# A change to a kernel

A Trainium2 kernel in raw Bass. Each change is traced through the code before it is run; then its result is given, and at the end why.

## The inputs

From the reference program:

~~~python
D_MODEL = 1024
BATCH = 1
SEQ = 512
DEPTH = 2
DEC_BATCH = 1
DEC_SEQ = 1024
PAST_LEN = 128
HEAD_DIM = 64
A_HEADS = 8
A_KV_HEADS = 2
A_GROUP = A_HEADS // A_KV_HEADS
WINDOW = 128
BLOCK = 128
N_BUCKETS = 32
MAX_DIST = 128
B_HEADS = 4
B_NOPE = 64
B_ROPE = 32
B_V = 64
Q_RANK = 192
KV_RANK = 128
ROPE_THETA = 10000.0
Q_BLOCK = 128
C_HEADS = 4
GRID_W = 64
KH_MAX = 8
KW = 16
A_W = A_HEADS * HEAD_DIM
A_KV_W = A_KV_HEADS * HEAD_DIM
B_W = B_HEADS * B_V
C_W = C_HEADS * HEAD_DIM
MIX_W = A_W + B_W + C_W
IN_SIZES = (A_W, A_KV_W, A_KV_W, A_W,
            Q_RANK, KV_RANK, B_ROPE, B_W,
            C_W, C_W, C_W, C_W)
IN_W = sum(IN_SIZES)
DEEPNORM_ALPHA = (2 * DEPTH) ** 0.25
DEEPNORM_BETA = (8 * DEPTH) ** -0.25
LN_EPS = 1e-5
RMS_EPS = 1e-6
NEG = -1e30
kernel_name = 'hybrid_parallel_heads_encoder'
_drawn_inputs = setup_inputs
def setup_inputs(seed: int = 0) -> dict:
    key = jax.random.key(seed)
    ks = jax.random.split(key, 20)
    f32 = jnp.float32
    nrm = lambda k, shape: jax.random.normal(k, shape, dtype=f32)
    col_scale = jnp.concatenate([
        jnp.full((n,), DEEPNORM_BETA if i in (2, 10) else 1.0, dtype=f32)
        for i, n in enumerate(IN_SIZES)])
    return {
        'x_prompt': nrm(ks[0], (BATCH, SEQ, D_MODEL)),
        'x_sample': nrm(ks[1], (DEC_BATCH, DEC_SEQ, D_MODEL)),
        'ln_in_g': 1.0 + 0.02 * nrm(ks[2], (D_MODEL,)),
        'ln_in_b': 0.02 * nrm(ks[3], (D_MODEL,)),
        't5_table': 0.1 * nrm(ks[4], (N_BUCKETS, A_HEADS)),
        'w_in': nrm(ks[5], (DEPTH, D_MODEL, IN_W)) * (D_MODEL ** -0.5) * col_scale,
        'w_uq': nrm(ks[6], (DEPTH, Q_RANK, B_HEADS * (B_NOPE + B_ROPE))) * (Q_RANK ** -0.5),
        'q_norm_g': 1.0 + 0.02 * nrm(ks[7], (DEPTH, Q_RANK)),
        'kv_norm_g': 1.0 + 0.02 * nrm(ks[8], (DEPTH, KV_RANK)),
        'w_uk': nrm(ks[9], (DEPTH, KV_RANK, B_HEADS * B_NOPE)) * (KV_RANK ** -0.5),
        'w_uv': nrm(ks[10], (DEPTH, KV_RANK, B_HEADS * B_V)) * (KV_RANK ** -0.5) * DEEPNORM_BETA,
        'sink': 0.5 * nrm(ks[11], (DEPTH, A_HEADS)),
        'rpb': 0.1 * nrm(ks[12], (DEPTH, C_HEADS, 2 * KH_MAX - 1, 2 * KW - 1)),
        'w_out': nrm(ks[13], (DEPTH, MIX_W, D_MODEL)) * (MIX_W ** -0.5) * DEEPNORM_BETA,
        'ln_g': 1.0 + 0.02 * nrm(ks[14], (DEPTH, D_MODEL)),
        'ln_b': 0.02 * nrm(ks[15], (DEPTH, D_MODEL)),
    }
def setup_inputs(seed=0):
    import zlib
    import numpy as np
    out = dict(_drawn_inputs(seed))
    spreads = {}
    factors = {'ln_in_g': 2.79,
     'ln_in_b': 2.975,
     't5_table': 8.0,
     'w_uq': 7.892,
     'q_norm_g': 8.0,
     'kv_norm_g': 8.0,
     'w_uk': 8.0,
     'w_uv': 6.987,
     'sink': 64.0,
     'rpb': 8.0,
     'w_out': 3.045}
    for name, (base, spread) in spreads.items():
        noise = np.random.default_rng([zlib.crc32(name.encode()), seed]).standard_normal(out[name].shape)
        drawn = base * np.exp(spread * noise) if base else spread * noise
        out[name] = __import__('jax').numpy.asarray(drawn.astype(out[name].dtype))
    for name, factor in factors.items():
        out[name] = (out[name] * factor).astype(out[name].dtype)
    return out
~~~

## The kernel

This version passes the check below. Parts that the changes do not touch are left out, as marked.

~~~python
from contextlib import ExitStack
import numpy as np
import concourse.bass as bass
from concourse import mybir
F32 = mybir.dt.float32
F32R = mybir.dt.float32r
BF16 = mybir.dt.bfloat16
ALU = mybir.AluOpType
ACT = mybir.ActivationFunctionType
AX = mybir.AxisListType
P = 128
DM = 1024
KC = DM // P
DEPTH = 2
SEQ_LEN = (512, 1024, 512, 1024)
RUNS = len(SEQ_LEN)
NTILES = tuple(n // P for n in SEQ_LEN)
TMAX = max(SEQ_LEN)
# ... lines 19 to 23 left out
A_HEADS, A_KV = 8, 2
WINDOW, N_BUCKETS, MAX_DIST = 128, 32, 128
B_HEADS, NOPE, ROPE, Q_RANK, KV_RANK = 4, 64, 32, 192, 128
BD = NOPE + ROPE
# ... lines 28 to 36 left out
UW = 256
# ... lines 38 to 48 left out
TOEP_OFF = (0, -8, -16)
TOEP_ROWS, TOEP_COLS = 23, 64
class Numbered:
    def __init__(self, keys):
        self.number = {k: i + 1 for i, k in enumerate(keys)}
        self.total = len(self.number)
    def __getitem__(self, key):
        return self.number[key]
# ... lines 57 to 63 left out
        if key[0] not in ("S", "PT"):
# ... lines 65 to 72 left out
def b_units(s):
    return [("B", qt, h) for qt in range(NTILES[s]) for h in range(B_HEADS)]
PHASES = ("AC", "B")
def ac_units(s):
    return a_units(s) + c_units(s)
def units_of(phase, s):
    return {"AC": ac_units, "B": b_units}[phase](s)
def key_tiles(u, s):
    if u[0] == "A":
        return min(u[1] + 2, NTILES[s]) - max(u[1] - 1, 0)
    if u[0] == "C":
        return 2 if NTILES[s] == 4 else 3
    return NTILES[s]
def halves_of(u, s):
    n = key_tiles(u, s)
    return [range(c, min(c + 4, n)) for c in range(0, n, 4)]
def halves_in_order(ph, s):
    U = units_of(ph, s)
    return [(u, hf) for j in range(0, len(U), 2) for hf in range(len(halves_of(U[j], s))) for u in U[j:j + 2]]
# ... lines 92 to 96 left out
def latent_order(s):
    NT = NTILES[s]
    return [x for t in range(NT + 2) for x in (("latT", t), ("bq", t - 2)) if 0 <= x[1] < NT]
def out_order(s):
    NT = NTILES[s]
    return [(u, t) for u in range(2) for t in range(NT)] + [(u, t + 2 - u) for t in range(NT + 1) for u in (2, 3)
                                                            if 0 <= t + 2 - u < NT]
# ... lines 104 to 133 stand in the diff
    (x_in, ln_in_g, ln_in_b, t5_table, w_in, w_uq, q_norm_g, kv_norm_g, w_uk, w_uv, sink, rpb,
     w_out, ln_g, ln_b, c_ident, c_onehot, c_pen, c_mask, c_cos, c_sin) = ins
    t5row = nc.dram_tensor("t5row", (A_HEADS, 512), F32, kind="Internal").ap()
    rpb_pad = nc.dram_tensor("rpb_pad", (DEPTH, C_HEADS, TOEP_ROWS, TOEP_COLS), F32, kind="Internal").ap()
    rpb_col = nc.dram_tensor("rpb_col", (DEPTH, C_HEADS, 3, 16, TOEP_ROWS, 32), F32, kind="Internal").ap()
# ... lines 139 to 141 left out
    def sb(name, shape, dt=F32, stack=None):
        return (stack or ctx).enter_context(nc.sbuf_tensor(name, shape, dt))
    def sem(name):
        return ctx.enter_context(nc.semaphore(name))
    with ctx:
# ... lines 147 to 159 left out
        w_stage = sb("w_stage", [P, 2, KC // 2, UW])
        cos = sb("cos", [P, NTMAX, 16])
        sin = sb("sin", [P, NTMAX, 16])
        biasA0 = sb("biasA0", [P, 2, 384])
        nsink = sb("nsink", [P, DEPTH * A_HEADS])
        sink_in = sb("sink_in", [P, DEPTH * A_HEADS])
        nmax = sb("nmax", [P, STAT_COLS])
        psums = sb("psums", [P, STAT_COLS])
        rinv = sb("rinv", [P, STAT_COLS])
# ... lines 169 to 177 left out
            x_hi = sb("x_hi", [P, KC, TMAX], F32R, st)
            x_lo = sb("x_lo", [P, KC, TMAX], F32R, st)
            tanh_g = sb("tanh_g", [P, 2, 512], F32, st)
            rope_k = sb("rope_k", [P, 4, NTMAX, 16], F32, st)
# ... lines 182 to 187 stand in the diff
                biasC = sb("biasC", [P, 3, 384], F32, st2)
                vwin = sb("vwin", [P, 16, 256], F32, st2)
            with ExitStack() as st2:
                wuq_sb = sb("wuq_sb", [P, 2, B_HEADS * BD], F32, st2)
                wuk_sb = sb("wuk_sb", [P, 256], F32, st2)
                wuv_sb = sb("wuv_sb", [P, 256], F32, st2)
                gq0 = sb("gq0", [P, 1], F32, st2)
                gq1 = sb("gq1", [P, 1], F32, st2)
                gkv = sb("gkv", [P, 1], F32, st2)
                pB = sb("pB", [P, 3, TMAX], F32, st2)
                cqT0, cqT1 = pB[:, 0, :], pB[:, 1, :]
                ckvT = sb("ckvT", [P, TMAX], F32, st2)
                vB = sb("vB", [P, NTMAX, 256], F32, st2)
                qB_lo = sb("qB_lo", [P, B_HEADS, TMAX], F32R, st2)
                qtok = sb("qtok", [P, NTMAX, B_HEADS * BD], F32, st2)
                rope_q = sb("rope_q", [P, 2, 4, B_HEADS * 16], F32, st2)
        onehot, pen = qkC[0:N_BUCKETS, 0, 0:512], qkC[0:A_HEADS, 0, 512:1024]
        t5_sb = qkC[0:N_BUCKETS, 1, 0:A_HEADS]
# ... lines 206 to 212 stand in the diff
        bank = [psum[:, b, :] for b in range(8)]
        S_WIDE = [(0, 1), (2, 3)]
        uses = BankUses()
        mm = [0]
# ... lines 217 to 219 left out
        for s, NT in enumerate(NTILES):
# ... lines 221 to 223 left out
            for u in IN_UNITS:
# ... lines 225 to 227 left out
                else:
                    order = feature_order(s, u)
                    for n, (c, j) in enumerate(order):
                        if u == "cg" and n == len(order) - 1:
                            for i, a in enumerate(ac_units(s)[:EARLY]):
                                uses.take(("S", s, a, 0), i % 4)
# ... lines 234 to 238 left out
            for ph in PHASES:
# ... lines 240 to 251 left out
                U = units_of(ph, s)
# ... lines 253 to 270 left out
        unit_index = {}
        half_list = [[x for ph in PHASES for x in halves(s, ph)] for s in range(RUNS)]
        for s in range(RUNS):
            half_index.update({(s, x): n for n, x in enumerate(half_list[s])})
            unit_index.update({(s, x): n % STAT_COLS for n, x in enumerate(x for ph in PHASES for x in units_of(ph, s))})
        def copied_by_act(s, u, hf):
            return half_index[s, (u, hf)] % 2 == 0
        all_units = [(s, u) for s in range(RUNS) for ph in PHASES for u in units_of(ph, s)]
        all_groups = [(s, ph, g) for s in range(RUNS) for ph in PHASES for g in range(len(units_of(ph, s)) // 4)]
        bank_full = [sem(f"bank{b}_full") for b in range(8)]
        bank_free = [sem(f"bank{b}_free") for b in range(8)]
        xin_loaded = [sem(f"xin{i}_loaded") for i in range(NTMAX)]
        w_loaded = [sem(f"w_half{i}_loaded") for i in range(2)]
        w_hi_done = [sem(f"w_half{i}_high") for i in range(2)]
        w_split = [sem(f"w_half{i}_split") for i in range(2)]
        lat_done = sem("lat_done")
        b_hi_done = sem("b_hi_done")
        x_hi_done = sem("x_hi_done")
        silu_done = sem("silu_done")
        bt_ms, bt_sqrt, bt_scaled = sem("bt_ms"), sem("bt_sqrt"), sem("bt_scaled")
        rope_k_done, rope_q_done = sem("rope_k_done"), sem("rope_q_done")
        sink_loaded, mask_loaded = sem("sink_loaded"), sem("mask_loaded")
# ... lines 293 to 304 stand in the diff
        ln_gain, ln_last, pre_gain, pre_gb = sem("ln_gain"), sem("ln_last"), sem("pre_gain"), sem("pre_gb")
        dve_step, pool_step = sem("dve_step"), sem("pool_step")
        pre_const, pre_t5, pre_rpb = sem("pre_const"), sem("pre_t5"), sem("pre_rpb")
        ident_loaded = sem("ident_loaded")
        pre_x = [sem(f"pre_x{n}") for n in range(12)]
        pre_mm, pre_neg, pre_scr = sem("pre_mm"), sem("pre_neg"), sem("pre_scr")
        pre_y = [sem(f"pre_y{c}") for c in range(4)]
        pre_yp = sem("pre_yp")
        pre_ln = [sem("pre_ln_" + n) for n in ("stat", "sqrt", "coef", "norm", "out")]
        pre_mem = sem("pre_mem")
        pre_pool, biasA0_loaded, rpb_spread = sem("pre_pool"), sem("biasA0_loaded"), sem("rpb_spread")
        probs_no = Numbered(all_units)
# ... lines 317 to 323 stand in the diff
        sink_no = Numbered([(s, u) for s in range(RUNS) for u in a_units(s)])
        biasC_no = Numbered([(s, u) for s in range(RUNS) for u in c_units(s)])
        ln_no = Numbered([(s, t) for s in range(RUNS) for t in range(NTILES[s])])
        qtok_no = lat_no = ln_no
        b_hi_no = Numbered([x for s in range(RUNS) for x in [("latT", s, t) for t in range(NTILES[s])] +
# ... lines 329 to 338 left out
        def last_gate(s):
            c, j = feature_order(s, "cg")[-1]
            return gate_no[s, "cg", c, j]
        def weight_parts(i, hf):
            u, k = UNITS[i], slice(4 * hf, 4 * hf + 4)
            hi, lo = w_hi[:, i % 2, k, :], w_lo[:, i % 2, k, :]
            if u not in HEADS_MIXED:
                w = P if u == "ak" else UW
                return [(w_stage[:, hf, :, 0:w], hi[:, :, 0:w], lo[:, :, 0:w])]
            src = w_stage[:, hf, :, :].rearrange("p k (g h n) -> p k g h n", g=2, h=2)
            hi, lo = (x.rearrange("p k (h g n) -> p k h g n", g=2, h=2) for x in (hi, lo))
            return [(src[:, :, :, j, :], hi[:, :, j, :, :], lo[:, :, j, :, :]) for j in range(2)]
        def split_low(eng, s, i, hf):
            eng.wait_ge(w_hi_done[hf], split_no[s, UNITS[i]])
            for src, hi, lo in weight_parts(i, hf):
                last = eng.tensor_tensor(lo, src, hi.bitcast(F32), ALU.subtract)
            last.then_inc(w_split[hf], 1)
        def wait_full(eng, key):
            b, n, _ = uses[key]
            eng.wait_ge(bank_full[b], n + 1)
            return bank[b]
# ... lines 360 to 371 left out
        def reversed_keys(ap, k0, n):
            return ap[:, 383 - k0:(383 - k0 - n) if k0 + n < 384 else None:-1]
# ... lines 374 to 396 left out
        def b_prelude(pe, s, NT, products):
# ... lines 398 to 421 left out
            for t in range(NT):
                pe.wait_ge(rope_q_done, qtok_no[s, t])
                ps = wait_free(pe, ("bqT", s, t))
                for h in range(B_HEADS):
                    last = nc.tensor.transpose(ps[0:BD, h * P:(h + 1) * P], qtok[:, t, h * BD:(h + 1) * BD], ident[:, :])
                last.then_inc(full(("bqT", s, t)), 1)
# ... lines 428 to 431 left out
        def _(pe):
            def products(key, out, part, pairs):
                for n, (w, x) in enumerate(pairs):
                    last = nc.tensor.matmul(out, w, x, start=(n == 0 and part != 1), stop=(n == len(pairs) - 1 and part != 0))
                if part != 0:
                    last.then_inc(full(key), 1)
            def transposes(s, kind, t):
                for hf in range(2):
                    key = (kind, s, t, hf)
                    ps = wait_free(pe, key)
                    for j in range(4):
                        c = 4 * hf + j
                        last = nc.tensor.transpose(ps[:, j * P:(j + 1) * P], x_place[t][:, c * P:(c + 1) * P], ident[:, :])
                    last.then_inc(full(key), 1)
# ... lines 446 to 470 left out
            def score(s, i, u):
                ring = 2 if dense_wide(u[0], s) else 4
                if i >= ring:
                    old = units_of("B" if u[0] == "B" else "AC", s)[i - ring]
                    if u[0] == "B":
                        pe.wait_ge(probs_done, probs_no[s, old])
                    else:
                        pe.wait_ge(score_done, score_no[s, old])
                if u[0] == "B":
                    _, qt, h = u
                    for c in range(SEQ_LEN[s] // 512):
                        ps = wait_free(pe, ("S", s, u, c))
                        qh, ql = qB_hi[0:BD, h, q_tile(qt)], qB_lo[0:BD, h, q_tile(qt)]
                        kh, kl = kB_hi[0:BD, h, 512 * c:512 * (c + 1)], kB_lo[h // 2][0:BD, h % 2, 512 * c:512 * (c + 1)]
                        products(("S", s, u, c), ps[:, :], None, [(qh, kh), (qh, kl), (ql, kh)])
                    return
                ps = wait_free(pe, ("S", s, u, 0))
                n = key_tiles(u, s) * P
                if u[0] == "A":
                    _, qt, kv, t = u
                    rows = slice(64 * kv, 64 * kv + 64)
                    k0 = max(qt - 1, 0) * P
                    w, x = qA[rows, t, q_tile(qt)], kA[rows, k0:k0 + n]
                else:
                    _, h, w_ = u
                    rb, b = divmod(w_, 4)
                    rows = slice(64 * (h % 2), 64 * (h % 2) + 64)
# ... lines 498 to 500 left out
                nc.tensor.matmul(ps[:, 0:n], w, x, start=True, stop=True).then_inc(full(("S", s, u, 0)), 1)
            def wait_copied(s, half):
                if copied_by_act(s, *half):
                    pe.wait_ge(pt_act, pt_act_no[s, half])
                else:
                    pe.wait_ge(pt_dve, pt_dve_no[s, half])
# ... lines 507 to 514 stand in the diff
                        wait_copied(s, half_list[s][before])
                    for c in halves_of(u, s)[hf]:
                        last = nc.tensor.transpose(ps[:, (c % 4) * P:(c % 4 + 1) * P], src[:, c * P:(c + 1) * P], ident[:, :])
                    last.then_inc(full(("PT", s, u, hf)), 1)
            def value_tile(s, u, c):
                if u[0] == "A":
                    _, qt, kv, t = u
                    return hT[:, max(qt - 1, 0) + c, H_AV + 64 * kv:H_AV + 64 * kv + 64]
                if u[0] == "C":
# ... lines 524 to 527 left out
            def values(s, ph, j):
                okey = ("O", s, ph, j // 2)
# ... lines 530 to 532 left out
                pair = units_of(ph, s)[2 * j:2 * j + 2]
                nk = key_tiles(pair[0], s)
                cols = slice(P * (j % 2), P * (j % 2) + P)
                for hf, chunks in enumerate(halves_of(pair[0], s)):
                    for u in pair:
                        wait_copied(s, (u, hf))
                    for c in chunks:
                        for k, u in enumerate(pair):
# ... lines 541 to 549 stand in the diff
                    last = nc.tensor.transpose(bank[b][:, 256 + P * m:256 + P * m + P], rinv_wide[:, P * m:P * m + P], ident[:, :])
                last.then_inc(bank_full[b], 1)
            for s, NT in enumerate(NTILES):
                def x_tiles(tiles):
# ... lines 554 to 570 left out
                def first_scores(n):
                    if n == len(feature_order(s, "cg")) - 1:
                        for u in ("aq1", "ak"):
                            wait_read(pe, last_use(s, u))
                        for i in range(EARLY):
# ... lines 576 to 585 left out
                for ph in PHASES:
                    U = units_of(ph, s)
# ... lines 588 to 604 left out
                for n, t in out_order(s):
# ... lines 606 to 610 left out
                    if n == 0:
                        pe.wait_ge(o_split, 2 * ln_no[s, t] - 1)
                    for h in range(2):
                        if n == 0 and h == 1:
                            pe.wait_ge(o_split, 2 * ln_no[s, t])
# ... lines 616 to 620 left out
        def _(act):
            def norm_rows(sems, buf, k):
                act.wait_ge(sems[2], k + 1)
                nc.scalar.activation(buf, buf, ACT.Identity, bias=ln_nm[:, k % 12:k % 12 + 1], scale=ln_rs[:, k % 12:k % 12 + 1]).then_inc(sems[3], 1)
            def norm_sqrt(sems, k):
                act.wait_ge(sems[0], k + 1)
                nc.scalar.activation(ln_sd[:, k % 12:k % 12 + 1], ln_mv[:, k % 12, 1:2], ACT.Sqrt, bias=eps[:, 0:1]).then_inc(sems[1], 1)
# ... lines 628 to 643 left out
            def exp_unit(s, i, u):
                n = key_tiles(u, s) * P
                j = unit_index[s, u]
                act.wait_ge(score_done, score_no[s, u])
                if u[0] == "B":
                    if i >= 3:
                        old = units_of("B", s)[i - 3]
                        wait_full(act, ("PT", s, old, len(halves_of(old, s)) - 1))
                    nc.scalar.activation(pB[:, i % 3, 0:n].rearrange("p (b n) -> p b n", n=512), b_scores(s, i), ACT.Exp, bias=nmax[:, j:j + 1], scale=-1.0,
                                         accum_out=psums[:, j:j + 1]).then_inc(probs_done, 1)
                else:
# ... lines 655 to 661 stand in the diff
                    ps = wait_full(act, ("PT", s, u, hf))
                    n = len(halves_of(u, s)[hf]) * P
                    nc.scalar.activation(pt_sb[:, half_index[s, (u, hf)] % 4, 0:n], ps[:, 0:n], ACT.Copy).then_inc(pt_act, 1)
            layer_ln = (ln_stat, ln_sqrt, ln_coef, ln_norm)
# ... lines 666 to 671 left out
            def split_high(s, i):
# ... lines 673 to 677 left out
                for hf in range(2):
                    pieces[hf] += weight_pieces(u, hf)
                    act.wait_ge(w_loaded[hf], 16 * pieces[hf])
                    for src, hi, _ in weight_parts(i, hf):
                        last = nc.scalar.activation(hi, src, ACT.Copy)
                    last.then_inc(w_hi_done[hf], 1)
            for s, NT in enumerate(NTILES):
# ... lines 685 to 698 left out
                for i, u in enumerate(IN_UNITS):
# ... lines 700 to 709 left out
                    if u in GATE_UNITS:
                        for c, j in feature_order(s, u):
# ... lines 712 to 717 left out
                            if g > 2:
                                act.wait_ge(silu_done, g - 2)
# ... lines 720 to 722 left out
                    elif u not in TOKEN_UNITS:
# ... lines 724 to 727 left out
                        for c, j in feature_order(s, u):
# ... lines 729 to 734 left out
                            src = ps
                            if u == "cq":
                                dst = dst.rearrange("p (w r x) -> p r w x", w=4, x=16)
                                src = ps.rearrange("p (r w x) -> p r w x", w=4, x=16)
                            nc.scalar.activation(dst, src, ACT.Copy, scale=scale).then_inc(free(key), 1)
# ... lines 740 to 750 left out
                for ph in PHASES:
                    U = units_of(ph, s)
# ... lines 753 to 777 left out
                    for i in range(len(U) + LAG_T):
                        if 0 <= i - LAG_T < len(U):
                            if dense_wide(ph, s):
                                for u in U[i // 2 * 2 - 2:i // 2 * 2]:
# ... lines 782 to 790 stand in the diff
                        k = slice(4 * h, 4 * h + 4)
                        nc.scalar.activation(x_hi[:, k, q_tile(t)], gT[:, k, q_tile(t)], ACT.Copy).then_inc(o_hi_done, 1)
                split_high(s, NU - 3)
                split_high(s, NU - 2)
# ... lines 795 to 799 left out
        def _(dve):
# ... lines 801 to 810 left out
            def norm_coef(sems, k):
                dve.wait_ge(sems[1], k + 1)
                link(nc.vector.reciprocal(ln_rs[:, k % 12:k % 12 + 1], ln_sd[:, k % 12:k % 12 + 1]))
                nc.vector.tensor_scalar(ln_nm[:, k % 12:k % 12 + 1], ln_mv[:, k % 12, 0:1], ln_rs[:, k % 12:k % 12 + 1], -1.0,
                                        ALU.mult, ALU.mult).then_inc(sems[2], 1)
            def norm_gain(norm, gain, buf, k, g):
                dve.wait_ge(norm, k + 1)
                nc.vector.tensor_tensor(buf, buf, g, ALU.mult).then_inc(gain, 1)
# ... lines 819 to 840 left out
            def low_part(s, t):
                for hf in range(2):
                    key = ("xT", s, t, hf)
                    dve.wait_ge(x_hi_done, xh_no[key])
                    c = slice(4 * hf, 4 * hf + 4)
                    nc.vector.tensor_tensor(x_lo[:, c, q_tile(t)], bank[uses[key][0]].rearrange("p (c n) -> p c n", c=4),
                                            x_hi[:, c, q_tile(t)].bitcast(F32), ALU.subtract).then_inc(free(key), 1)
            def bound_scores(s, i, u):
                n, j = key_tiles(u, s) * P, unit_index[s, u]
                if u[0] == "B":
                    for c in range(SEQ_LEN[s] // 512):
                        wait_full(dve, ("S", s, u, c))
                    nc.vector.tensor_reduce(nmax[:, j:j + 1], b_scores(s, i), AX.XY, ALU.min).then_inc(score_done, 1)
                    return
                ps = wait_full(dve, ("S", s, u, 0))
                if i >= P_SLOTS:
                    wait_full(dve, ("PT", s, units_of("AC", s)[i - P_SLOTS], 0))
                if u[0] == "A":
                    _, qt, kv, t = u
                    h = 4 * kv + t
# ... lines 861 to 872 stand in the diff
                if not copied_by_act(s, u, hf):
# ... lines 874 to 879 stand in the diff
                dve.wait_ge(probs_done, probs_no[s, u])
                nc.vector.reciprocal(rinv[:, j:j + 4], psums[:, j:j + 4]).then_inc(rinv_done, 1)
            def sub_tiles(ps, u, at):
                ap = ps[:, at:at + 256].rearrange("p (q n) -> p q n", q=2)
# ... lines 884 to 896 stand in the diff
                k, t = ln_no[s, NTILES[s] - 1] - 1, NTILES[s] - 1
                norm_coef((ln_stat, ln_sqrt, ln_coef), k)
                for back in (2, 1, 0):
                    norm_gain(ln_norm, ln_gain, z_place(t - back), k - back, qkC[:, 0, :])
            for s, NT in enumerate(NTILES):
# ... lines 902 to 908 left out
                if s == 0:
                    dve.wait_ge(pre_mm, 1)
                    nc.vector.scalar_tensor_tensor(out=t5_neg[:, :], in0=bank[3][0:A_HEADS, :], scalar=-1.0, in1=pen,
                                                   op0=ALU.mult, op1=ALU.add).then_inc(pre_neg, 1)
                    split_low(dve, s, 1, 1)
                    dve.wait_ge(pre_rpb, 16 * DEPTH * C_HEADS)
                    nc.vector.tensor_scalar(pad_neg[:, :, :], pad_sb, -1.0, None, ALU.mult).then_inc(pre_neg, 1)
                    dve.wait_ge(sink_loaded, 16 * DEPTH)
                    link(nc.vector.tensor_scalar(nsink[:, :], sink_in[:, :], -1.0, None, ALU.mult))
                for i, u in enumerate(IN_UNITS):
# ... lines 919 to 922 left out
                    if u in GATE_UNITS:
                        for c, j in feature_order(s, u):
# ... lines 925 to 934 left out
                            nc.vector.scalar_tensor_tensor(out=gate, in0=tanh_g[:, (g - 1) % 2, :], scalar=1.0, in1=gate,
                                                           op0=ALU.add, op1=ALU.mult).then_inc(silu_done, 1)
# ... lines 937 to 948 left out
                    if u == "tb":
# ... lines 950 to 952 left out
                        for t in range(NT):
                            for j, (c0, w) in enumerate(((0, Q_RANK), (BT_KV, KV_RANK))):
                                lat = hT[:, t, H_BT + c0:H_BT + c0 + w]
                                last = nc.vector.tensor_tensor_reduce(
# ... lines 957 to 960 left out
                        last.then_inc(bt_ms, 1)
                    if u == "tc":
# ... lines 963 to 970 left out
                        for t in range(NT):
                            for j, (c0, w) in enumerate(((0, Q_RANK), (BT_KV, KV_RANK))):
                                lat = hT[:, t, H_BT + c0:H_BT + c0 + w]
                                last = nc.vector.tensor_scalar(lat, lat, rms[:, 2, 2 * t + j:2 * t + j + 1], None, ALU.mult)
                        last.then_inc(bt_scaled, 1)
                for ph in PHASES:
                    U = units_of(ph, s)
                    if ph == "B":
                        for t in range(NT):
# ... lines 980 to 982 left out
                            src = bank[uses[key][0]][NOPE:BD, 3 * P:4 * P].unsqueeze(1).broadcast_to([ROPE, 2, P])
                            for k, lo in enumerate(kB_lo):
                                last = nc.vector.tensor_tensor(lo[NOPE:BD, :, q_tile(t)], src,
                                                               kB_hi[NOPE:BD, 2 * k:2 * k + 2, q_tile(t)].bitcast(F32), ALU.subtract)
                            last.then_inc(free(key), 1)
                        for h in range(B_HEADS):
                            for c in range(SEQ_LEN[s] // 512):
                                key = ("bk", s, h, c)
                                dve.wait_ge(b_hi_done, b_hi_no[key])
                                tok = slice(512 * c, 512 * (c + 1))
# ... lines 993 to 998 left out
                        for t in range(NT):
                            key = ("bqT", s, t)
                            dve.wait_ge(b_hi_done, b_hi_no[key])
                            nc.vector.tensor_tensor(qB_lo[0:BD, :, q_tile(t)],
# ... lines 1003 to 1023 stand in the diff
                        dve.wait_ge(o_hi_done, 2 * ln_no[s, t] - 1 + h)
                        nc.vector.tensor_tensor(x_lo[:, k, q_tile(t)], gT[:, k, q_tile(t)], x_hi[:, k, q_tile(t)].bitcast(F32),
                                                ALU.subtract).then_inc(o_split, 1)
                for n, t in out_order(s):
# ... lines 1028 to 1036 left out
                    nc.vector.scalar_tensor_tensor(out=z, in0=z, scalar=ALPHA, in1=ps[:, 0:UW], op0=ALU.mult,
# ... lines 1038 to 1047 left out
                if s == RUNS - 1:
                    norm_tail(s)
                    dve.wait_ge(ln_gain, ln_no[s, NT - 1])
                    last = z_place(NT - 1)
                    nc.vector.tensor_tensor(last, last, qkC[:, 1, :], ALU.add).then_inc(ln_last, 1)
        @block.gpsimd
        def _(pool):
# ... lines 1055 to 1075 left out
            def spread_rinv(s, ph, g):
                at = unit_index[s, units_of(ph, s)[4 * g]]
                pool.wait_ge(rinv_done, group_no[s, ph, g])
                if g:
                    wait_full(pool, ("O", s, ph, g - 1))
                nc.gpsimd.tensor_copy(rinv_wide[:, :].rearrange("p (u n) -> p u n", u=4),
                                      rinv[:, at:at + 4].unsqueeze(2).broadcast_to([P, 4, 64])).then_inc(rinv_spread, 1)
# ... lines 1083 to 1085 left out
            for s, NT in enumerate(NTILES):
# ... lines 1087 to 1100 left out
                U = units_of("AC", s)
                for hf in range(2):
                    pool.wait_ge(w_split[hf], split_no[s, "o0"])
                def sink_column(i):
                    _, _, kv, t = U[i]
# ... lines 1106 to 1112 stand in the diff
                    n = key_tiles(U[i], s) * P
                    slot = h // 2
                    first = len(a_units(s))
                    if i == first:
                        pool.wait_ge(mask_loaded, 16 * (s + 1))
                    if (i - first) % 8 == 0:
                        pool.wait_ge(toep_loaded[slot], 16 * (rb + 1 + tiles_of_runs(s) // 4))
                    if i >= first + 3:
# ... lines 1121 to 1139 stand in the diff
                bias_rows(s, range(NT - 1 if s == RUNS - 1 else NT - 3))
        @block.sync
        def _(sp):
            def spread(src, n):
                return bass.AP(src.tensor, src.offset, [[0, P], [1, n]])
            def load_input(n):
                src = x_in[0][0, n * P:(n + 1) * P, :] if n < 4 else x_in[1][0, (n - 4) * P:(n - 3) * P, :]
                sp.dma_start(pre_bufs[n], src).then_inc(pre_x[n], 16)
            wi = [w_in[l].rearrange("(k p) n -> p k n", p=P) for l in range(DEPTH)]
            wo = [w_out[l].rearrange("(k p) n -> p k n", p=P) for l in range(DEPTH)]
            def load_unit(s, i, hf):
# ... lines 1151 to 1153 left out
                k = slice(4 * hf, 4 * hf + 4)
                if u in TWO_PIECES:
                    for kv, c in enumerate(TWO_PIECES[u]):
                        sp.dma_start(w_stage[:, hf, :, P * kv:P * kv + P], wi[s // 2][:, k, c:c + P]).then_inc(w_loaded[hf], 16)
                    return
                if u[0] == "o":
                    cols = slice(UW * int(u[1]), UW * int(u[1]) + UW)
                    if hf == 0:
                        for kv in range(A_KV):
                            rows = w_out[s // 2][256 * kv:256 * kv + 256, cols].rearrange("(t n) c -> n t c", n=64)
                            sp.dma_start(w_stage[64 * kv:64 * kv + 64, hf, :, :], rows).then_inc(w_loaded[hf], 16)
                        return
                    src = wo[s // 2][:, k, cols]
                else:
                    c = FIRST_COL[u]
                    src = wi[s // 2][:, k, c:c + (P if u == "ak" else UW)]
                sp.dma_start(w_stage[:, hf, :, 0:src.shape[-1]], src).then_inc(w_loaded[hf], 16)
# ... lines 1171 to 1176 left out
            def spread_columns(layer, h):
                for ty in range(3):
                    src = rpb_pad[layer][h].rearrange("r c -> (r c)")
                    src = bass.AP(src.tensor, src.offset + 1 - TOEP_OFF[ty], [[1, 16], [TOEP_COLS, TOEP_ROWS], [1, 32]])
                    sp.dma_start(rpb_col[layer, h, ty], src).then_inc(rpb_spread, 16)
            def spread_rows(layer, h):
                for rt in range(2):
                    for ty in range(3):
                        base = ((layer * C_HEADS + h) * 3 + ty) * 16 * TOEP_ROWS * 32
                        src = bass.AP(rpb_col.tensor, base + (0, 4)[rt] * 32, [[32, 8], [TOEP_ROWS * 32, 16], [1, 384]])
                        sp.dma_start(rpb_tile[layer, rt, h, ty].rearrange("(r c) n -> r c n", c=16), src).then_inc(rpb_spread, 16)
            for s, NT in enumerate(NTILES):
                T = SEQ_LEN[s]
                layer = s // 2
                if s == 0:
# ... lines 1192 to 1200 left out
                    for dst, src in ((onehot, c_onehot), (pen, c_pen), (t5_sb, t5_table), (_all(cos), c_cos), (_all(sin), c_sin)):
                        sp.dma_start(dst, src).then_inc(pre_const, 16)
# ... lines 1203 to 1237 left out
                sp.dma_start(cv_dram[s, 0:T, :].rearrange("(t p) n -> p t n", p=P), hT[:, 0:NT, H_CV:H_CV + 256]).then_inc(cv_stored, 16)
# ... lines 1239 to 1244 left out
                sp.wait_ge(silu_done, last_gate(s))
# ... lines 1246 to 1263 left out
                for dst, src in ((wuq_sb[:, 0, :], wuq[0:P, :]), (wuq_sb[0:64, 1, :], wuq[P:Q_RANK, :]), (wuk_sb[:, :], w_uk[layer]),
                                 (wuv_sb[:, :], w_uv[layer]), (gq0[:, :], g[0:P].unsqueeze(1)), (gq1[0:64, :], g[P:Q_RANK].unsqueeze(1)),
                                 (gkv[:, :], kv_norm_g[layer].unsqueeze(1))):
                    sp.dma_start(dst, src).then_inc(bw_loaded, 16)
# ... lines 1268 to 1270 left out
                wait_full(sp, ("PT", s, units_of("AC", s)[-1], 0))
# ... lines 1272 to 1274 left out
                wait_full(sp, ("S", s, last_b, T // 512 - 1))
# ... lines 1276 to 1319 left out
    for s, T in enumerate(SEQ_LEN[:2]):
# ... lines 1321 to 1353 left out
~~~

## The check

Each version is built for the chip and then run in the instruction-level simulator with its race detector on. The run must end, and the outputs must be finite and agree with the reference within bounds. A version can fail by a data race, a semaphore race, a deadlock, NaN or inf, wrong values, a read of memory that it has not written, or a refusal by the build. The simulator fills memory that was never written with NaN and refuses most reads of bytes that still belong to an earlier tile.

## Change 1, to the kernel above

~~~diff
--- before.py
+++ after.py
@@ -104,30 +104,38 @@
 def pe_steps(ph, s):
     n = len(units_of(ph, s)) // 2
     steps = []
+    if ph == "AC":
+        for j in range(1, n + 2):
+            if EARLY <= 2 * j + 2 < 2 * n:
+                steps += [("S", 2 * j + 2), ("S", 2 * j + 3)]
+            if 0 <= j - 1 < n:
+                steps.append(("T", j - 1, 0))
+            if j - 2 >= 2 and (j - 2) % 2 == 0:
+                steps.append(("R", (j - 2) // 2 - 1))
+            if 0 <= j - 2 < n:
+                steps.append(("V", j - 2))
+        return steps + [("R", n // 2 - 1)]
     late = 1 if dense_wide(ph, s) else 2
     for j in range(n + late):
         if j < n:
             steps.append(("S", 2 * j))
-            if ph != "B":
-                steps.append(("S", 2 * j + 1))
         if 0 <= j - 1 < n:
             steps.append(("T", j - 1, 0))
-        if j - late >= 2 and (j - late) % 2 == 0:
-            steps.append(("R", (j - late) // 2 - 1))
-        if j < n and ph == "B":
+        if j < n:
             steps.append(("S", 2 * j + 1))
         if 0 <= j - 1 < n and late == 1:
             steps.append(("T", j - 1, 1))
         if 0 <= j - late < n:
             steps.append(("V", j - late))
-    return steps + [("R", n // 2 - 1)]
+    return steps
 def dense_wide(ph, s):
     return ph == "B" and SEQ_LEN[s] > 512
 def tiles_of_runs(s):
     return sum(NTILES[:s])
 LAG_T = 2
 EARLY = 4
-P_SLOTS = 5
+P_SLOTS = 6
+LEAD = 2
 Z_IN_H = NTMAX * H_W // DM
 STAT_COLS = 32
 def encoder_kernel(nc, ins, y_out):
@@ -182,6 +190,7 @@
         with ExitStack() as st:
             pt_sb = sb("pt_sb", [P, 4, 512], F32, st)
             with ExitStack() as st2:
+                pAC_last = sb("pAC_last", [P, 385], F32, st2)
                 biasA = sb("biasA", [P, 3, 2, 384], F32, st2)
                 maskC = sb("maskC", [P, 12, 384], mybir.dt.uint16, st2)
                 toep = sb("toep", [P, 2, 6, 384], F32, st2)
@@ -206,7 +215,9 @@
         pad_sb = qkC[0:C_HEADS * TOEP_ROWS, 1, 128:128 + DEPTH * TOEP_COLS].rearrange("p (l c) -> p l c", l=DEPTH)
         pre_g, pre_b = hflat[:, 3 * DM:4 * DM], hflat[:, 4 * DM:5 * DM]
         kB_lo = [w[:, 1].rearrange("p k n -> p (k n)").rearrange("p (h n) -> p h n", h=2) for w in (w_hi, w_lo)]
-        pAC = w_stage[:, :, :, :].rearrange("p h k n -> p (h k n)")[:, 0:P_SLOTS * 385].rearrange("p (u n) -> p u n", n=385)
+        pAC = w_stage[:, :, :, :].rearrange("p h k n -> p (h k n)")[:, 0:5 * 385].rearrange("p (u n) -> p u n", n=385)
+        def p_slot(i):
+            return pAC[:, i % P_SLOTS, :] if i % P_SLOTS < 5 else pAC_last[:, :]
         t5_neg = hT[0:A_HEADS, 0, 0:512]
         pad_neg = hT[0:C_HEADS * TOEP_ROWS, 1, 0:DEPTH * TOEP_COLS].rearrange("p (l c) -> p l c", l=DEPTH)
         psum = ctx.enter_context(nc.psum_tensor("psum", [P, 8, 512], F32))
@@ -293,12 +304,13 @@
         biasA_loaded = [sem(f"biasA{t}_loaded") for t in (1, 2, 3)]
         toep_loaded = [sem(f"toep{i}_loaded") for i in range(2)]
         cv_stored, vwin_loaded, bw_loaded = sem("cv_stored"), sem("vwin_loaded"), sem("bw_loaded")
+        inv_done, norm_done = sem("inv_done"), sem("norm_done")
         biasC_done, sink_put = sem("biasC_done"), sem("sink_put")
         score_done = sem("score_done")
         probs_done = sem("probs_done")
         pt_act, pt_dve = sem("pt_act"), sem("pt_dve")
         rinv_done, rinv_spread, gate_scaled = sem("rinv_done"), sem("rinv_spread"), sem("gate_scaled")
-        o_hi_done, o_split, values_done = sem("o_hi_done"), sem("o_split"), sem("values_done")
+        o_hi_done, o_split = sem("o_hi_done"), sem("o_split")
         lnp_loaded, y_stored = sem("lnp_loaded"), sem("y_stored")
         z_loaded = [sem(f"z{i}_loaded") for i in range(NTMAX)]
         ln_stat, ln_sqrt, ln_coef, ln_norm, ln_out = (sem("ln_" + n) for n in ("stat", "sqrt", "coef", "norm", "out"))
@@ -317,7 +329,9 @@
         score_no = probs_no
         pt_act_no = Numbered([(s, h) for s in range(RUNS) for ph in PHASES for h in halves(s, ph) if copied_by_act(s, *h)])
         pt_dve_no = Numbered([(s, h) for s in range(RUNS) for ph in PHASES for h in halves(s, ph) if not copied_by_act(s, *h)])
-        group_no = Numbered(all_groups)
+        group_no = Numbered([(s, ph, g) for s, ph, g in all_groups if units_of(ph, s)[4 * g][0] == "C"])
+        inv_no = Numbered([(s, u) for s, u in all_units if u[0] != "C"])
+        norm_no = Numbered([(s, u, hf) for s, u in all_units if u[0] != "C" for hf in range(len(halves_of(u, s)))])
         xh_no = Numbered([("xT", s, t, i) for s in range(RUNS) for t in range(NTILES[s]) for i in range(2)])
         split_no = Numbered([(s, u) for s in range(RUNS) for u in UNITS])
         gate_no = Numbered([(s, u, c, j) for s in range(RUNS) for u in GATE_UNITS for c, j in feature_order(s, u)])
@@ -507,8 +521,11 @@
             def transpose_probs(s, ph, j, hf):
                 for i in (2 * j, 2 * j + 1):
                     u = units_of(ph, s)[i]
-                    pe.wait_ge(probs_done, probs_no[s, u])
-                    src = pB[:, i % 3, :] if ph == "B" else pAC[:, i % P_SLOTS, :]
+                    if u[0] == "C":
+                        pe.wait_ge(probs_done, probs_no[s, u])
+                    else:
+                        pe.wait_ge(norm_done, norm_no[s, u, hf])
+                    src = pB[:, i % 3, :] if ph == "B" else p_slot(i)
                     ps = wait_free(pe, ("PT", s, u, hf))
                     before = half_index[s, (u, hf)] - 2
                     if before >= 0:
@@ -541,9 +558,11 @@
                             slot = half_index[s, (u, hf)] % 4
                             last = nc.tensor.matmul(bank[b][64 * k:64 * k + 64, cols], value_tile(s, u, c),
                                                     pt_sb[:, slot, (c % 4) * P:(c % 4 + 1) * P], start=(c == 0), stop=(c == nk - 1))
-                if ph == "B" and 2 * j + 2 == len(units_of(ph, s)):
-                    last.then_inc(values_done, 1)
+                if pair[0][0] != "C" and j % 2:
+                    last.then_inc(bank_full[b], 1)
             def spread_sums(s, ph, g):
+                if units_of(ph, s)[4 * g][0] != "C":
+                    return
                 b = uses["O", s, ph, g][0]
                 pe.wait_ge(rinv_spread, group_no[s, ph, g])
                 for m in range(2):
@@ -655,7 +674,7 @@
                     m = n + 1 if u[0] == "A" else n
                     if u[0] == "A":
                         act.wait_ge(sink_put, sink_no[s, u])
-                    nc.scalar.activation(pAC[:, i % P_SLOTS, 0:m], pAC[:, i % P_SLOTS, 0:m], ACT.Exp, bias=nmax[:, j:j + 1],
+                    nc.scalar.activation(p_slot(i)[:, 0:m], p_slot(i)[:, 0:m], ACT.Exp, bias=nmax[:, j:j + 1],
                                          scale=-1.0, accum_out=psums[:, j:j + 1]).then_inc(probs_done, 1)
             def pt_copy(s, u, hf):
                 if copied_by_act(s, u, hf):
@@ -782,9 +801,10 @@
                                     pt_copy(s, u, i % 2)
                             else:
                                 pt_copy(s, U[i - LAG_T], 0)
-                        if (EARLY if ph == "AC" else 0) <= i < len(U):
-                            exp_unit(s, i, U[i])
-                act.wait_ge(values_done, s + 1)
+                        k = i + LEAD if ph == "AC" else i
+                        if (EARLY if ph == "AC" else 0) <= k < len(U):
+                            exp_unit(s, k, U[k])
+                wait_full(act, ("O", s, "B", NT - 1))
                 for t in range(NT):
                     wait_read(act, ("O", s, "B", t))
                     for h in range(2):
@@ -861,12 +881,12 @@
                     k0 = P if qt == 0 else 0
                     if t and qt == 0 and kv == 0:
                         dve.wait_ge(biasA_loaded[t - 1], 16 * (s + 1))
-                    nc.vector.tensor_tensor_reduce(out=pAC[:, i % P_SLOTS, 0:n], in0=ps[:, 0:n], in1=reversed_keys(biasA[:, t - 1, kv, :] if t else biasA0[:, kv, :], k0, n),
+                    nc.vector.tensor_tensor_reduce(out=p_slot(i)[:, 0:n], in0=ps[:, 0:n], in1=reversed_keys(biasA[:, t - 1, kv, :] if t else biasA0[:, kv, :], k0, n),
                                                    scale=1.0, scalar=nsink[:, A_HEADS * (s // 2) + h:A_HEADS * (s // 2) + h + 1], op0=ALU.add, op1=ALU.min,
                                                    accum_out=nmax[:, j:j + 1]).then_inc(score_done, 1)
                 else:
                     dve.wait_ge(biasC_done, biasC_no[s, u])
-                    nc.vector.tensor_tensor_reduce(out=pAC[:, i % P_SLOTS, 0:n], in0=ps[:, 0:n], in1=biasC[:, i % 3, 0:n],
+                    nc.vector.tensor_tensor_reduce(out=p_slot(i)[:, 0:n], in0=ps[:, 0:n], in1=biasC[:, i % 3, 0:n],
                                                    scale=1.0, scalar=3e38, op0=ALU.add, op1=ALU.min,
                                                    accum_out=nmax[:, j:j + 1]).then_inc(score_done, 1)
             def pt_copy(s, u, hf):
@@ -874,6 +894,10 @@
                     ps = wait_full(dve, ("PT", s, u, hf))
                     n = len(halves_of(u, s)[hf]) * P
                     nc.vector.tensor_copy(pt_sb[:, half_index[s, (u, hf)] % 4, 0:n], ps[:, 0:n]).then_inc(pt_dve, 1)
+            def unit_inverse(s, u):
+                j = unit_index[s, u]
+                dve.wait_ge(probs_done, probs_no[s, u])
+                nc.vector.reciprocal(rinv[:, j:j + 1], psums[:, j:j + 1]).then_inc(inv_done, 1)
             def group_rinv(s, ph, g):
                 u = units_of(ph, s)[4 * g + 3]
                 j = unit_index[s, u] - 3
@@ -884,13 +908,16 @@
                 return ap.rearrange("p q (r c) -> p q r c", c=16) if u[0] == "C" else ap
             def group_scale(s, ph, g):
                 ps = wait_full(dve, ("O", s, ph, g))
-                if g == 0:
-                    dve.wait_ge(silu_done, last_gate(s))
                 dst = gate_slice(s, ph, g)
                 nc.vector.tensor_tensor(dst, sub_tiles(ps, units_of(ph, s)[4 * g], 256), dst, ALU.mult).then_inc(gate_scaled, 1)
             def group_out(s, ph, g):
-                dve.wait_ge(gate_scaled, group_no[s, ph, g])
                 key = ("O", s, ph, g)
+                if units_of(ph, s)[4 * g][0] == "C":
+                    dve.wait_ge(gate_scaled, group_no[s, ph, g])
+                else:
+                    wait_full(dve, key)
+                    if g == 0:
+                        dve.wait_ge(silu_done, last_gate(s))
                 dst = gate_slice(s, ph, g)
                 nc.vector.tensor_tensor(dst, sub_tiles(bank[uses[key][0]], units_of(ph, s)[4 * g], 0), dst, ALU.mult).then_inc(free(key), 1)
             def norm_tail(s):
@@ -1003,21 +1030,26 @@
                                                     bank[uses[key][0]][0:BD, :].rearrange("p (h n) -> p h n", h=4),
                                                     qB_hi[0:BD, :, q_tile(t)].bitcast(F32), ALU.subtract).then_inc(free(key), 1)
                     lag = 8 if dense_wide(ph, s) else 10
-                    for i in range(len(U) + lag - 2):
-                        if (EARLY if ph == "AC" else 0) <= i < len(U):
-                            bound_scores(s, i, U[i])
+                    for i in range(-1 if ph == "AC" else 0, len(U) + lag - 2):
+                        k = i + LEAD if ph == "AC" else i
+                        if (EARLY if ph == "AC" else 0) <= k < len(U):
+                            bound_scores(s, k, U[k])
+                        if 0 <= k - 1 < len(U) and U[k - 1][0] != "C":
+                            unit_inverse(s, U[k - 1])
                         if 0 <= i - LAG_T < len(U):
                             if dense_wide(ph, s):
                                 for u in U[i // 2 * 2 - 2:i // 2 * 2]:
                                     pt_copy(s, u, i % 2)
                             else:
                                 pt_copy(s, U[i - LAG_T], 0)
-                        if i >= 5 and (i - 5) % 4 == 0 and i - 5 < len(U):
+                        if i >= 5 and (i - 5) % 4 == 0 and i - 5 < len(U) and U[i - 5][0] == "C":
                             group_rinv(s, ph, (i - 5) // 4)
-                        if i >= lag and (i - lag) % 4 == 0 and i - lag < len(U):
+                        if i >= lag and (i - lag) % 4 == 0 and i - lag < len(U) and U[i - lag][0] == "C":
                             group_scale(s, ph, (i - lag) // 4)
-                        if i > lag and (i - lag) % 4 == 1 and i - lag - 1 < len(U):
+                        if i > lag and (i - lag) % 4 == 1 and i - lag - 1 < len(U) and U[i - lag - 1][0] == "C":
                             group_out(s, ph, (i - lag) // 4)
+                        if i >= lag - 2 and (i - lag + 2) % 4 == 0 and i - lag + 2 < len(U) and U[i - lag + 2][0] != "C":
+                            group_out(s, ph, (i - lag + 2) // 4)
                 for t in range(NT):
                     for h in range(2):
                         k = slice(4 * h, 4 * h + 4)
@@ -1106,7 +1138,7 @@
                     n, h = key_tiles(U[i], s) * P, A_HEADS * (s // 2) + 4 * kv + t
                     if i >= P_SLOTS:
                         wait_full(pool, ("PT", s, U[i - P_SLOTS], 0))
-                    nc.gpsimd.tensor_copy(pAC[:, i % P_SLOTS, n:n + 1], nsink[:, h:h + 1]).then_inc(sink_put, 1)
+                    nc.gpsimd.tensor_copy(p_slot(i)[:, n:n + 1], nsink[:, h:h + 1]).then_inc(sink_put, 1)
                 def window_bias(i):
                     _, h, w = U[i]
                     rb, b = divmod(w, 4)
@@ -1121,19 +1153,31 @@
                         pool.wait_ge(score_done, score_no[s, U[i - 3]])
                     nc.gpsimd.tensor_tensor(biasC[:, i % 3, 0:n], maskC[:, 4 * (s % 2) + w, 0:n].bitcast(BF16),
                                             reversed_keys(toep[:, slot, 3 * (h % 2) + WIN_TYPE[b], :], 0, n), ALU.add).then_inc(biasC_done, 1)
-                for i in range(-2, len(U) + 3):
-                    if i >= 6 and (i - 6) % 4 == 0:
+                def normalise(u, p, hf, n):
+                    j = unit_index[s, u]
+                    pool.wait_ge(inv_done, inv_no[s, u])
+                    cols = slice(512 * hf, 512 * hf + n)
+                    nc.gpsimd.tensor_scalar(p[:, cols], p[:, cols], rinv[:, j:j + 1], None, ALU.mult).then_inc(norm_done, 1)
+                for i in range(EARLY):
+                    sink_column(i)
+                for i in range(LEAD, len(U)):
+                    if i >= EARLY:
+                        (sink_column if U[i][0] == "A" else window_bias)(i)
+                    k = i - LEAD
+                    if k >= 0 and U[k][0] == "A":
+                        normalise(U[k], p_slot(k), 0, key_tiles(U[k], s) * P)
+                    if i >= 6 and (i - 6) % 4 == 0 and U[i - 6][0] == "C":
                         spread_rinv(s, "AC", (i - 6) // 4)
-                    if i + 2 < len(U):
-                        (sink_column if U[i + 2][0] == "A" else window_bias)(i + 2)
+                spread_rinv(s, "AC", len(U) // 4 - 1)
                 for t in range(NT):
                     wait_read(pool, ("bq", s, t))
                     q = qtok[:, t, :].rearrange("p (h n) -> p h n", h=4)
                     c, sn = (a[:, t, :].unsqueeze(1).broadcast_to([P, 4, 16]) for a in (cos, sin))
                     tmp = [rope_q[:, t % 2, k, :].rearrange("p (h n) -> p h n", h=4) for k in range(4)]
                     rotate((q[:, :, NOPE:NOPE + 16], q[:, :, NOPE + 16:BD]), c, sn, tmp, rope_q_done)
-                for g in range(len(b_units(s)) // 4):
-                    spread_rinv(s, "B", g)
+                for i, u in enumerate(b_units(s)):
+                    for hf in range(len(halves_of(u, s))):
+                        normalise(u, pB[:, i % 3, :], hf, 512)
                 for i in range(len(IN_UNITS) + 1, NU):
                     split_low(pool, s, i, 0)
                 pool.wait_ge(lnp_loaded, 32 * (s + 1))
~~~

### Trace

1. The hunks in order.
- `pe_steps`: AC gets its own step list, with scores two pairs ahead. "R" steps leave the B list. `P_SLOTS` becomes 6 and `LEAD` is 2.
- SBUF: `pAC_last` [P, 385] F32 comes first in the AC `st2` stack. `p_slot(i)` selects five slots in `w_stage` or this one.
- Semaphores: `inv_done` and `norm_done` are new, `values_done` goes. `group_no` now counts C groups only; `inv_no` and `norm_no` count A and B.
- PE: `transpose_probs` waits `norm_done` for A and B. `values` increments `bank_full` for them on odd `j`, and `spread_sums` returns early for them.
- ACT: `exp_unit` uses `p_slot` and runs at `k = i + LEAD`; the end of B waits on the last O bank.
- DVE: `unit_inverse` is added, `bound_scores` runs at `k = i + LEAD`, and A/B `group_out` comes at `lag - 2` without `gate_scaled`.
- Pool: `normalise` is added, and the AC loop is re-indexed around `sink_column`, `window_bias` and `spread_rinv`.

2. PE's AC list, by hand for NT=4. A gives 4·2·4 = 32 units. C has four heads by four windows, so 16 units, 32 to 47, and n = 24 pairs. At j=1 the steps are S4, S5, T0. At j=2 they are S6, S7, T1, V0. At j=4 they are S10, S11, T3, R0, V2, where R0 follows V1 from j=3. Scores 0 to 3 come from `first_scores`. At j=25 V(23) is issued, then the final R(11). Every score, transpose and value step occurs once.

3. Does the O bank still get one full increment per group? For A and B `if pair[0][0] != "C" and j % 2` fires on the second pair of four units, and `spread_sums` returns. For C only `spread_sums` increments. The count is one either way. The Trainium skill's TensorE page says matmuls complete in program order, so the increment on the last matmul covers the group.

4. Is `normalise` legal on Pool? `p[:, cols]` is SBUF (`w_stage`, `pAC_last` or `pB`), and `rinv[:, j:j + 1]` is an SBUF per-partition scalar. No PSUM operand appears. Order is ACT exp, `probs_done`, DVE reciprocal, `inv_done`, Pool multiply, `norm_done`, PE transpose. The sink column at n is left unscaled, and transposes do not read it. The value path is sound.

5. Does a `rinv` column get overwritten before Pool reads it? A column returns after 32 units. `unit_inverse(n+32)` needs the exp of n+32, which follows a bound that waited for the PT of n+26, transposed after its own norm on the same in-order Pool chain. That closes.

6. The B chain, dense case, one middle pair. PE issues S(2j), T(j-1,0), S(2j+1), T(j-1,1), V(j-1). T needs the norm of 2j-1, hence `unit_inverse(2j-1)`, which DVE performs at i=2j after `bound_scores(2j)`. S(2j) is issued before T, so nothing loops. The last unit's inverse comes at i=len(U), inside the range since lag-2 is at least 6.

7. The AC chain among A units. Pool at i writes the sink of i after the PT of i-6, whose norm Pool issued at i-4. `normalise(i-2)` needs the inverse of i-2, at DVE's k=i-1, before `bound_scores(i)`. Sinks through unit i are present for every exp this needs. A units advance.

8. The AC chain among C units is a separate question, since two loops were shifted. On DVE the iteration begins
`k = i + LEAD if ph == "AC" else i`, then `bound_scores(s, k, U[k])`, and only later `group_rinv(s, ph, (i - 5) // 4)`. For the first C group, g=8, units 32 to 35, the group condition holds at i=37. There k=39, so `bound_scores` of unit 39 stands in front of `group_rinv`.

9. What does the bound of unit 39 need? It executes `dve.wait_ge(biasC_done, biasC_no[s, u])`. Unit 39 is the eighth C unit of run 0, so the value is 8. `biasC_done` rises by 1 in `window_bias`, called only by
`(sink_column if U[i][0] == "A" else window_bias)(i)` in Pool's loop. The eighth increment therefore comes at Pool's i=39.

10. Pool reaches i=38 first. `window_bias(38)` makes `biasC_done` 7. U[36] is C, so no normalise follows. Then `if i >= 6 and (i - 6) % 4 == 0 and U[i - 6][0] == "C"` holds, since 32 is a multiple of 4 and U[32] is C. It calls `spread_rinv(s, "AC", 8)`, which starts with `pool.wait_ge(rinv_done, group_no[s, ph, g])`, value 1. The sole increment of `rinv_done` is in `group_rinv`.

11. So Pool at i=38 waits for DVE's `group_rinv` at i=37; DVE at i=37 first waits for `biasC_done` 8, which Pool would issue at i=39. Neither queue can pass its wait. Could another increment help? `biasC_done` and `rinv_done` have no other printed producer, and `group_no` for g=8 is 1 with nothing counted before it. The Trainium skill states that the VectorE and GpSimdE queues are strict FIFO, so later work does not slip ahead.

12. Check against the old indexing, to be sure the offset is real. Formerly Pool at i=38 had already issued the bias through unit 39 by `i + 2` at i=37, and DVE at i=37 bounded unit 37. DVE now moves two units ahead, and Pool's bias no longer leads its spread. The spread sits one unit too early, and the cycle is independent of timing.

13. `pAC_last` against its stack neighbours. The second `st2` starts at the same place, so `wuq_sb[:, 0, :]` (1536 bytes) probably lies over `pAC_last` (1540 bytes). C units use slot 5: units 35, 41, 47. SP loads `wuq_sb` before the printed `wait_full(sp, ("PT", s, units_of("AC", s)[-1], 0))`. The wait governing that load is in lines left out, so a race with unit 35 is possible but cannot be settled here.

14. First use of `pAC_last` over `x_hi`: Pool's `sink_column(5)` at i=5 follows `normalise(U[0])`, whose inverse DVE issues after its gate loop, hence after the last feature products of PE. That closes.

15. Weighing. The circular wait between `spread_rinv` of group 8 and `bound_scores` of unit 39 occurs in run 0 on every schedule. The overlay in step 13 could be reported earlier but rests on unseen lines. The forecast is a deadlock, with a data race as the second possibility.

Verdict before the run: it deadlocks (chance of passing: 3 in 100).

### Result

The version read memory that it had not written, or went out of bounds.

~~~text
RuntimeError: Attempt to read data for sbuf tensor pAC_last (id: 39) accessed memory that's potentially conflicting with
  - wuq_sb (line 151, 
~~~

## Trying a fix

Step 13 found the pair: pAC_last (id: 39) is read after the load of wuq_sb took its bytes; the message is cut after "line 151,". pAC_last needs bytes that no load touches during AC. The deadlock of steps 8 to 12 also holds; spread_rinv must follow the fourth-next bias.

~~~diff
--- before.py
+++ after.py
@@ -191,5 +191,4 @@
             pt_sb = sb("pt_sb", [P, 4, 512], F32, st)
             with ExitStack() as st2:
-                pAC_last = sb("pAC_last", [P, 385], F32, st2)
                 biasA = sb("biasA", [P, 3, 2, 384], F32, st2)
                 maskC = sb("maskC", [P, 12, 384], mybir.dt.uint16, st2)
@@ -197,4 +196,5 @@
                 biasC = sb("biasC", [P, 3, 384], F32, st2)
                 vwin = sb("vwin", [P, 16, 256], F32, st2)
+                pAC_last = sb("pAC_last", [P, 385], F32, st2)
             with ExitStack() as st2:
                 wuq_sb = sb("wuq_sb", [P, 2, B_HEADS * BD], F32, st2)
@@ -1167,6 +1167,6 @@
                     if k >= 0 and U[k][0] == "A":
                         normalise(U[k], p_slot(k), 0, key_tiles(U[k], s) * P)
-                    if i >= 6 and (i - 6) % 4 == 0 and U[i - 6][0] == "C":
-                        spread_rinv(s, "AC", (i - 6) // 4)
+                    if i >= 7 and (i - 7) % 4 == 0 and U[i - 7][0] == "C":
+                        spread_rinv(s, "AC", (i - 7) // 4)
                 spread_rinv(s, "AC", len(U) // 4 - 1)
                 for t in range(NT):
~~~

At the end of its stack pAC_last lies under qtok and rope_q, likely written only after the AC transposes; 59396 bytes stay below the B stack's 60416. wuq_sb again meets only biasA. Bias 39 now precedes spread 8, and the last loop spread falls on i=47, so each group is spread once. The risks are tanh_g, which likely shares the new bytes, and waits or bank orders in left-out lines. Chance of passing: 77 in 100.

The patched version passed the check.

The pass bears out moving `pAC_last` off `wuq_sb`'s bytes. It does not prove the later spread alone, as no run tested that hunk by itself. The patch cures the fault; Pool issues each looped C spread one unit later. "60416" omits the 12 bytes of `gq0`, `gq1` and `gkv`; "each group" means each C group. The patched version was not run on a chip.

## Why change 1 failed

The deciding rule comes from the message: most reads of bytes as the old tensor are refused once another tensor has written them last. Before the change `biasA` lay at the head of the scope, and only A units read it, so a load after them met no reader.

The second fault has its own rule: two in-order queues may not each wait for an increment that the other issues behind its own wait. It stands on the printed code; no run reached it.

A chip could be harmed by the first fault (not run): the load can replace probabilities still in use, and the Trainium skill's architecture page calls unsynchronised access to the same memory a real hazard.

The trace in hindsight. Step 13 found the pair and named unit 35, then left it as "possible but cannot be settled here"; step 15 ranked the deadlock first because it holds "on every schedule". Certainty was taken for earliness.

The trace's own numbers give the order. DVE bounds unit 35 at i=33, and its exp and transpose need nothing from `group_rinv` at i=37, where the stall begins. A conflict on unit 29, the A unit that uses slot 5 before unit 35, is therefore met without passing that stall, before the run could be found deadlocked. The printed SP wait on the last AC unit stands after the weight loads, and the old tenant `biasA` ended with the A units; together these made an early load likely. Step 15's runner-up should also have included a read of another tensor's bytes. Step 5's argument covers AC units only, since `bound_scores` returns for a B unit before its PT wait; the result does not turn on it.

The patched version does not have the deadlock of steps 8 to 11: Pool issues `spread_rinv` for group 8 at i=39, after the bias of unit 39.

To carry over. When a new buffer goes at the head of a scoped allocation, compare its last reader with the gate on whatever the next scope puts at that address. When two faults are found, order them by the unit at which each is met.
